# A change to a kernel

A Trainium2 kernel in Tile. Each change is traced through the code before it is run; then its result is given, and at the end why.

## The inputs

From the reference program:

~~~python
D_MODEL = 1024
BATCH = 1
SEQ = 1024
DEPTH = 2
HEAD_DIM = 64
A_WIDTH = D_MODEL // 2
A_HEADS = A_WIDTH // HEAD_DIM
CHUNK = 128
B_WIDTH = D_MODEL // 2
CONV_WIDTH = 31
IN_WIDTH = 2 * A_WIDTH + 2 * B_WIDTH
ATTN_HEADS = D_MODEL // HEAD_DIM
DILATED_PATTERNS = ((128, 1), (512, 4), (2048, 16))
BLOCK = 128
ROPE_THETA = 10000.0
D_FF = 2816
FFN_CONV_WIDTH = 3
EPS = 1e-6
NEG = -1e30
kernel_name = 'hybrid_gmlp_conformer_dilated_attn_block'
_drawn_inputs = setup_inputs
def setup_inputs(seed: int = 0) -> dict:
    key = jax.random.key(seed)
    keys = iter(jax.random.split(key, 32))
    n_even = (DEPTH + 1) // 2
    n_odd = DEPTH // 2
    f32 = jnp.float32
    def nrm(shape, scale):
        return jax.random.normal(next(keys), shape, f32) * scale
    def gain(shape):
        return 1.0 + nrm(shape, 0.02)
    return {
        'x': nrm((BATCH, SEQ, D_MODEL), 1.0),
        'even_norm_g': gain((n_even, D_MODEL)),
        'even_w_in': nrm((n_even, D_MODEL, IN_WIDTH), D_MODEL ** -0.5),
        'even_b_in': nrm((n_even, IN_WIDTH), 0.02),
        'even_v_ln_g': gain((n_even, A_WIDTH)),
        'even_v_ln_b': nrm((n_even, A_WIDTH), 0.02),
        'even_w_s': nrm((n_even, A_HEADS, CHUNK, CHUNK), CHUNK ** -0.5),
        'even_b_s': gain((n_even, A_HEADS, CHUNK)),
        'even_conv_w': nrm((n_even, CONV_WIDTH, B_WIDTH), CONV_WIDTH ** -0.5),
        'even_conv_b': nrm((n_even, B_WIDTH), 0.02),
        'even_conv_ln_g': gain((n_even, B_WIDTH)),
        'even_conv_ln_b': nrm((n_even, B_WIDTH), 0.02),
        'even_w_out': nrm((n_even, A_WIDTH + B_WIDTH, D_MODEL), (A_WIDTH + B_WIDTH) ** -0.5),
        'odd_norm_g': gain((n_odd, D_MODEL)),
        'odd_w_qkv': nrm((n_odd, D_MODEL, 3 * D_MODEL), D_MODEL ** -0.5),
        'odd_w_o': nrm((n_odd, D_MODEL, D_MODEL), D_MODEL ** -0.5),
        'ffn_norm_g': gain((DEPTH, D_MODEL)),
        'ffn_w_up': nrm((DEPTH, D_MODEL, 2 * D_FF), D_MODEL ** -0.5),
        'ffn_conv_w': nrm((DEPTH, FFN_CONV_WIDTH, 2 * D_FF), FFN_CONV_WIDTH ** -0.5),
        'ffn_conv_b': nrm((DEPTH, 2 * D_FF), 0.02),
        'ffn_w_down': nrm((DEPTH, D_FF, D_MODEL), D_FF ** -0.5),
        'final_norm_g': gain((D_MODEL,)),
    }
def setup_inputs(seed=0):
    import zlib
    import numpy as np
    out = dict(_drawn_inputs(seed))
    spreads = {}
    factors = {'even_norm_g': 3.247,
     'even_b_in': 3.333,
     'even_v_ln_g': 8.0,
     'even_v_ln_b': 8.0,
     'even_b_s': 6.438,
     'even_conv_b': 3.103,
     'even_conv_ln_g': 5.223,
     'even_conv_ln_b': 6.072,
     'odd_norm_g': 8.0,
     'ffn_norm_g': 3.229,
     'ffn_conv_b': 3.214,
     'final_norm_g': 2.74}
    for name, (base, spread) in spreads.items():
        noise = np.random.default_rng([zlib.crc32(name.encode()), seed]).standard_normal(out[name].shape)
        drawn = base * np.exp(spread * noise) if base else spread * noise
        out[name] = jnp.asarray(drawn.astype(out[name].dtype))
    for name, factor in factors.items():
        out[name] = (out[name] * factor).astype(out[name].dtype)
    return out
~~~

## The kernel

This version passes the check below. Parts that the changes do not touch are left out, as marked.

~~~python
from collections import deque
from contextlib import ExitStack
import numpy as np
import concourse.bass as bass
import concourse.tile as tile
from concourse import mybir
from concourse.masks import make_identity
from concourse._compat import with_exitstack
F32 = mybir.dt.float32
F32R = mybir.dt.float32r
AF = mybir.ActivationFunctionType
ALU = mybir.AluOpType
P = 128
D = 1024
S = 1024
NT = S // P
KT = D // P
HALF = 512
# ... lines 19 to 37 left out
N_EXTRA2 = 2
V_LAG = 9
V_LOW = 2
MIX_LAG = 8
W_AT = 6
W_DELAY = 6
U_AHEAD = 16
# ... lines 45 to 55 stand in the diff
D_TAIL = 6
RAMP_AT = 56
W_SUMS_FROM = 4
W_SUMS_UP = 9
W_SUMS_AT = 20
START_AT = 8
N_PLAIN = 2
class Ticker:
    def __init__(self):
        self.t = 0
        self.due = {}
        self.hooks = []
    def after(self, n, fn, late=0):
        self.due.setdefault(self.t + n, []).append((late, len(self.due), fn))
    def tick(self, n=1):
        for _ in range(n):
            self.t += 1
            for _, _, fn in sorted(self.due.pop(self.t, []), key=lambda e: e[0]):
                fn()
            for h in self.hooks:
                h()
    def until(self, cond):
        guard = 0
        while not cond():
            self.tick()
            guard += 1
            assert guard < 10000
    def drain(self):
        while self.due:
            self.tick()
class Meter:
    def __init__(self, eng, fixed, per_elem):
        self.eng, self.fixed, self.per_elem = eng, fixed, per_elem
        self.backlog = 0.0
# ... lines 90 to 102 left out
def block_kernel(ctx, tc, io, out):
# ... lines 104 to 108 left out
    tk.hooks.append(lambda: (vec.step(1.28), pool.step(1.3)))
    after, tick = tk.after, tk.tick
# ... lines 111 to 116 left out
    dpool = ctx.enter_context(
        tc.tile_pool(name="dpool", bufs=1, space=bass.MemoryType.DRAM))
    uid = [0]
    def nm(base):
        uid[0] += 1
        return f"{base}_{uid[0]}"
    def stile(shape=(P, D), dt=F32, name="s"):
        return spool.tile(list(shape), dt, tag="s", name=nm(name))
    def bank(name="ps"):
        return pspool.tile([P, HALF], F32, tag="ps", name=nm(name))
    def htile(shape=(P, 2, D), dt=F32R, name="h"):
        return hpool.tile(list(shape), dt, tag="h", name=nm(name))
    def hpair(shape, name):
        t = htile([P, 2, int(np.prod(shape[1:]))], name=name)
# ... lines 131 to 138 left out
    def param(key, shape, l=None):
        t = cpool.tile(list(shape), F32, tag=key, name=nm(key))
        nc.sync.dma_start(t, io[key] if l is None else io[key][l])
        return t
    def f32v(ap):
        return ap.bitcast(F32)
    def hi_of(hi, src):
        nc.scalar.copy(hi, src)
    def lo_of(lo, src, hi, eng=None):
        (eng or vec).tensor_tensor(lo, src, f32v(hi), op=ALU.subtract)
    def split(src, hi, lo, eng=None):
        hi_of(hi, src)
        lo_of(lo, src, hi, eng)
    class Weights:
        def __init__(self, groups):
            self.items = [s for g in groups for s in g]
            self.sizes = [len(g) for g in groups]
            self.gi = 0
            self.nf = 0
            self.raws = deque()
            self.parts = deque()
            self.lo_eng = None
            self.lo_at = 1
        def fetch(self):
            if self.nf < len(self.items):
                raw = stile(name="wr")
                nc.sync.dma_start(raw, self.items[self.nf])
                self.nf += 1
                self.raws.append(raw)
        def split_next(self, now=False):
# ... lines 169 to 172 left out
            raw = self.raws.popleft()
            hi, lo = hpair([P, D], "w")
            hi_of(hi, raw)
            def low():
                lo_of(lo, raw, hi, self.lo_eng)
                self.fetch()
            if now:
                low()
            else:
                after(self.lo_at, low)
            self.parts.append((hi, lo))
        def take(self, spread, delay=0):
            n = self.sizes[self.gi]
            self.gi += 1
            while len(self.parts) < n:
                self.split_next(True)
            ws = [self.parts.popleft() for _ in range(n)]
            if self.gi < len(self.sizes):
                left = self.sizes[self.gi] - len(self.parts)
                for i in range(left):
                    after(1 + delay + i * spread, self.split_next)
            return ws
    def mm3(out_ap, st, mv, first, last):
        nc.tensor.matmul(out_ap, st[0], mv[0], start=first, stop=False)
        nc.tensor.matmul(out_ap, st[0], mv[1], start=False, stop=False)
        nc.tensor.matmul(out_ap, st[1], mv[0], start=False, stop=last)
# ... lines 199 to 212 left out
        inv_sqrt_seed(sm, v, y0)
        inv_sqrt_newton(sm, v, y0, t, y)
    def load_gain(row):
        gb = stile(name="gb")
        nc.sync.dma_start(gb, io["norm_g"][row:row + 1, :].partition_broadcast(P))
        return gb
# ... lines 219 to 228 stand in the diff
            return self.blocks[(t, b)]
        def at(self, t):
            def pick(k, cs=slice(0, HALF)):
                hi, lo = self.block(t, k // 4)
                return hi[:, k % 4, cs], lo[:, k % 4, cs]
            return pick
        def wait(self, t):
            tk.until(lambda: self.done[t] == 4)
            return self.at(t)
        def wait_tile(self, i):
            tk.until(lambda: self.done[i // 4] > i % 4)
            return self.at(i // 4)
# ... lines 241 to 258 left out
    def norm_tile(i, x_t, gb, hT, on_pool, start=False, more=0):
        st = {}
# ... lines 261 to 266 left out
        def d():
            st["ps"] = []
            for b in range(2):
# ... lines 270 to 272 left out
                    nc.tensor.transpose(ps[:, k * P:(k + 1) * P], st["xn"][:, ks], ident)
                st["ps"].append(ps)
        def e():
            c0 = (i % 4) * P
            src = st["ps"]
            if hT.raw is not None:
                hT.raw[i] = r = stile([P, 2, HALF], name="xr")
# ... lines 280 to 285 stand in the diff
                split(v, hh[:, :, c0:c0 + P], hl[:, :, c0:c0 + P])
            hT.done[i // 4] += 1
        if start:
            after(1, a, 3)
            after(2, lambda: st["mean"](), 1)
            after(3, c)
            after(3, d)
# ... lines 293 to 299 left out
    def first_half(hT, ws, outs):
        for q in range(2):
            x = hT.wait_tile(2 * q + 1)
            cs = slice(q * 256, q * 256 + 256)
            for n, (wh, wl) in enumerate(ws):
                whv = wh.rearrange("p (k c) -> p k c", k=KT)
                wlv = wl.rearrange("p (k c) -> p k c", k=KT)
                if q == 0:
                    outs[(n, 0)] = bank("psu")
                for k in range(KT):
                    mm3(outs[(n, 0)][:, cs], (whv[:, k, :], wlv[:, k, :]),
                        x(k, cs), k == 0, k == KT - 1)
                    if k % 4 == 3:
                        yield
    def up_units(hT, ws, outs, done=None, early=False):
        if early:
            yield from first_half(hT, ws, outs)
            for n in range(len(ws)):
                after(1, lambda n=n: done(n, 0))
        for t in range(1 if early else 0, 2):
            x = hT.wait(t)
            for n, (wh, wl) in enumerate(ws):
                whv = wh.rearrange("p (k c) -> p k c", k=KT)
                wlv = wl.rearrange("p (k c) -> p k c", k=KT)
                ps = bank("psu")
                outs[(n, t)] = ps
                for k in range(KT):
                    mm3(ps, (whv[:, k, :], wlv[:, k, :]), x(k), k == 0, k == KT - 1)
                    if k == KT - 1 and done is not None:
                        after(1, lambda n=n, t=t: done(n, t))
                    if k % 2 == 1:
                        yield
    def drive(gen):
        for _ in gen:
            tick()
    def down_units(acts, ws, xs, then=None, to=None, tiles=range(NT)):
        to = to or xs
        n = len(ws)
        for i in tiles:
            for t in range(2):
                sl = slice(t * HALF, (t + 1) * HALF)
                ps = bank("psd")
                for j in range(n):
                    ah, al = acts[j]
                    mm3(ps, (ah(i), al(i)), (ws[j][0][:, sl], ws[j][1][:, sl]),
                        j == 0, j == n - 1)
                    if j % 2 == 1 and j < n - 1:
                        yield
                after(1, lambda i=i, sl=sl, ps=ps: vec.tensor_tensor(
                    to[i][:, sl], ps, xs[i][:, sl], op=ALU.add))
                yield
            if then is not None:
# ... lines 352 to 354 left out
    def tok_view(hi, lo):
        return (lambda i: hi[:, i * P:(i + 1) * P], lambda i: lo[:, i * P:(i + 1) * P])
    def mix(x_src, hT, then, late):
# ... lines 358 to 361 left out
        sides = dpool.tile([NC4, P, S], F32, tag="sides", name="sides")
# ... lines 363 to 375 left out
        def pe_taps():
            hh, hl = pe["h"]
            for t in range(2):
                ps = bank("psk")
                for m in range(PE_TAPS):
                    s = 2 * m
                    o = 0 if t else s
                    rows = slice(t * HALF + o - s, (t + 1) * HALF - s)
                    dh, dl = pe["d"][m]
                    for n, (d, h) in enumerate(((dh, hh), (dh, hl), (dl, hh))):
# ... lines 386 to 389 left out
                    if m % 2 == 1:
                        tick()
                nc.scalar.activation(accs[-1][:, t * HALF:(t + 1) * HALF], ps, AF.Identity,
                                     bias=cb[:, NC4 - 1:NC4])
            conv_todo.extend(pe["taps"])
        def queue_conv(c, h):
            acc = stile(name="acc")
            accs.append(acc)
# ... lines 398 to 402 left out
            else:
                taps = [j for j in taps if j % 2 or j <= CONV_W - 1 - 2 * PE_TAPS]
                pe["h"] = stile(dt=F32R, name="hh"), stile(dt=F32R, name="hl")
                hi_of(pe["h"][0], h)
                after(1, lambda: lo_of(pe["h"][1], h, pe["h"][0]))
            def dma_tap(j):
# ... lines 409 to 411 left out
                if start:
                    pool.memset(t[:, :s], 0.0)
                    nc.scalar.activation(t[:, s:], h[:, :S - s], AF.Copy,
# ... lines 415 to 417 left out
                def add():
                    if start:
                        nc.gpsimd.dma_start(sides[c], t)
                    else:
                        nc.gpsimd.dma_start(sides[c][:, s:], t[:, :S - s], accum_op=ALU.add)
# ... lines 423 to 432 left out
            def dve_tap(j):
                s = CONV_W - 1 - j
                vec.scalar_tensor_tensor(
                    acc[:, s:], h[:, :S - s], cw[:, c, j:j + 1], acc[:, s:],
# ... lines 437 to 445 left out
        def background():
            ready = [c for c in dma_todo if dma_todo[c] and tk.t >= dma_last[c] + DMA_STEPS]
            if ready and tk.t >= max(dma_last.values()) + DMA_PACE:
                c = min(ready, key=lambda c: (dma_last[c], c))
                dma_last[c] = tk.t
                dma_todo[c].popleft()()
            while conv_todo and vec.backlog < slack[0]:
                conv_todo.popleft()()
        tk.hooks.append(background)
        after(DIAG_AT, diagonals)
        for c in range(NC4):
            outs, st = {}, {}
            def done(n, t, c=c, outs=outs, st=st):
                if n != 1:
                    return
                sl = slice(t * HALF, (t + 1) * HALF)
                if t == 0:
                    st["sig"], st["h"] = stile(name="sig"), stile(name="h")
                nc.scalar.activation(st["sig"][:, sl], outs[(1, t)], AF.Sigmoid,
                                     bias=b_in[:, 12 + c:13 + c])
                vec.scalar_tensor_tensor(
                    st["h"][:, sl], outs[(0, t)], b_in[:, 8 + c:9 + c], st["sig"][:, sl],
# ... lines 468 to 470 left out
            drive(up_units(hT, weights.take(3, 0 if c else W_DELAY), outs, done, c == 0))
# ... lines 472 to 476 left out
        vhs = [(stile([P, NT, P], F32R, name="vh"), stile([P, NT, P], F32R, name="vl"))
               for _ in range(NC4)]
        v_pair = {}
        def v_chain(i, ps):
# ... lines 481 to 504 left out
            def d(e):
                for p4 in range(NC4):
                    hi_of(vhs[p4][0][:, i - 1 + e, :], zs[:, e, p4 * P:(p4 + 1) * P])
            def d2(e):
                for p4 in range(NC4):
                    lo_of(vhs[p4][1][:, i - 1 + e, :], zs[:, e, p4 * P:(p4 + 1) * P],
# ... lines 511 to 520 left out
        ws = weights.take(3)
# ... lines 522 to 524 left out
        for i in range(NT):
            if i == PE_TAPS_AT:
                pe_taps()
            x = hT.wait(i // 4)
            cs = slice((i % 4) * P, (i % 4 + 1) * P)
            ps = bank("psv")
            for k in range(KT):
                wh, wl = ws[k // 2]
                sl = slice((k % 2) * AW, (k % 2 + 1) * AW)
                mm3(ps, x(k, cs), (wh[:, sl], wl[:, sl]), k == 0, k == KT - 1)
                if k % 2 == 1:
                    if k == KT - 1:
                        v_chain(i, ps)
                    tick()
# ... lines 539 to 541 left out
        nc.gpsimd.affine_select(
            out=wsT_r, in_=wsT_r, compare_op=ALU.is_ge, fill=0.0, base=0,
            pattern=[[0, A_HEADS], [1, P]], channel_multiplier=-1)
        wsh, wsl = hpair([P, A_HEADS, P], "ws")
        after(4, lambda: hi_of(wsh, wsT_r))
        after(7, lambda: lo_of(wsl, wsT_r, wsh))
        us = {}
        yas = {}
        def mix_pair(c):
            st = {}
            def a():
                vh, vl = vhs[c]
                st["ps"] = []
                for e in range(2):
# ... lines 556 to 560 left out
                    st["ps"].append(ps)
# ... lines 562 to 569 left out
            def d():
                st["pt"] = []
                for t in range(2):
# ... lines 573 to 576 left out
                    st["pt"].append(pt)
            def e():
                u = us[c]
                for t in range(2):
                    sl = slice(t * HALF, (t + 1) * HALF)
                    vec.tensor_tensor(u[:, sl], st["pt"][t], u[:, sl], op=ALU.mult)
                yh, yl = hpair([P, S], "ya")
                hi_of(yh, u)
                after(1, lambda: lo_of(yl, u, yh))
# ... lines 586 to 590 left out
        for c in range(NC4):
            outs = {}
            def done(n, t, c=c, outs=outs):
                if t == 0:
                    us[c] = stile(name="u")
                sl = slice(t * HALF, (t + 1) * HALF)
                nc.scalar.activation(us[c][:, sl], outs[(0, t)], AF.Gelu_apprx_tanh,
# ... lines 598 to 600 left out
            ws = weights.take(2)
            if c < NC4 - 1:
                after(U_NEXT, weights.split_next)
            drive(up_units(hT, ws, outs, done))
        ybs = {}
        def yb_chain(t):
# ... lines 607 to 609 left out
            def turn(q):
# ... lines 611 to 615 left out
                st["ps"].append(ps)
# ... lines 617 to 688 left out
        ws, f = weights.take(4), then(xs)
# ... lines 690 to 695 left out
    class DownOperands:
        A = {"a11": 0, "a12": 1, "a22": 2, "s2": 3, "s3": 4, "s4": 5, "s1": 6}
        B = {"t1": 0, "t3": 1, "t4": 2, "t2": 3}
        def __init__(self, l):
            self.a = dpool.tile([NKP, 7, P, HALF], F32, tag=f"act{l}", name=f"act{l}")
            self.t = dpool.tile([NKP, 4, P, HALF], F32, tag=f"wt{l}", name=f"wt{l}")
            self.w = io["w_down"][l]
            self.rows, self.raw = {}, {}
        def put(self, j, y):
            n = j // 2
            if j % 2 == 0:
                self.rows[n] = y
                nc.sync.dma_start(self.a[n, 0], y[:, 0:HALF])
                return
            a1, a2 = (t.rearrange("p (z c) -> p z c", z=2) for t in (self.rows.pop(n), y))
            self.store(self.a, n, 1, a2)
            def sums():
                pool.tensor_tensor(a2[:, 1, :], a1[:, 1, :], a2[:, 1, :], op=ALU.add)
                pool.tensor_tensor(a1[:, 1, :], a1[:, 0, :], a1[:, 1, :], op=ALU.subtract)
                pool.tensor_tensor(a1[:, 0, :], a2[:, 1, :], a1[:, 0, :], op=ALU.subtract)
                pool.tensor_tensor(a2[:, 0, :], a2[:, 0, :], a1[:, 0, :], op=ALU.subtract)
                after(1, lambda: (self.store(self.a, n, 3, a1), self.store(self.a, n, 5, a2)))
            after(4, sums)
# ... lines 719 to 733 left out
        def load(self, a, b, n):
            t = stile([P, 2, HALF], name="ab")
            nc.sync.dma_start(t[:, 0, :], self.a[n, self.A[a]])
            if b in self.B:
                src = self.t[n, self.B[b]]
            else:
                k, h = 2 * n + int(b[1]) - 1, int(b[2]) - 1
                src = self.w[k * P:(k + 1) * P, h * HALF:(h + 1) * HALF]
            nc.sync.dma_start(t[:, 1, :], src)
            return t
    def up_phase(n_pairs, src, consumer, each=lambda j: None):
        raws = {}
        first = [[] for _ in range(N_PLAIN)]
        def fetch(j):
            if j < n_pairs:
                raws[j] = (stile(name="wr"), stile(name="wr"))
                for n, w in enumerate(src(j)):
# ... lines 751 to 753 left out
        def first_part(j):
            hi, lo = stile(dt=F32R, name="wh"), stile(dt=F32R, name="wl")
            raw = raws[j][len(first[j])]
            hi_of(hi, raw)
            after(1, lambda: lo_of(lo, raw, hi))
            first[j].append((hi, lo))
# ... lines 760 to 764 left out
        def plain(j, hT):
            tk.until(lambda: len(first[j]) == 2)
            cv, outs = consumer(j), {}
            return up_units(hT, first[j], outs, lambda n, t: cv.put(n, t, outs[(n, t)]))
        prep = {}
        def split_s(src, shape=(P, 2, HALF)):
            hi, lo = stile(shape, F32R, name="wh"), stile(shape, F32R, name="wl")
            hi_of(hi, src)
            after(1, lambda: lo_of(lo, src, hi))
            return hi, lo
        def plan(j, lead, early=0):
# ... lines 776 to 783 left out
            def sums():
                g, v = two(raws[j][0]), two(raws[j][1])
                s12, s4 = stile([P, 2, HALF], name="s12"), stile([P, 2, HALF], name="s4")
# ... lines 787 to 795 left out
            def s4_parts():
                hl = stile([P, 2, HALF], F32R, name="w4")
                hi_of(hl[:, 0, :], o["s4r"][:, 0, :])
                after(1, lambda: lo_of(hl[:, 1, :], o["s4r"][:, 0, :], hl[:, 0, :]))
                o["s4"] = hl
            after(lead - 6 - early, gate_parts)
# ... lines 802 to 805 left out
        def product(ps, a, b, first, last):
            (ah, al), (bh, bl) = a, b
            ah, al = view(ah), view(al)
            for k in range(4):
                st, mv = (ah[:, k, :], al[:, k, :]), (bh[:, k, :], bl[:, k, :])
                f, e = first and k == 0, last and k == 3
# ... lines 812 to 815 left out
                if k % 2 == 1:
                    tick()
        T, sums = {}, {}
        tails = deque()
        def t_sums(hT, i):
            r0, r1 = hT.raw[i], hT.raw[i + 4]
# ... lines 822 to 826 left out
        def t_parts(i, m):
            if m not in T:
                T[m] = operand(f"t{m}")
            hi, lo = T[m]
            c = slice(i * P, (i + 1) * P)
            v = sums[i][m].rearrange("p (k t) -> p k t", k=4)
            split(v, hi[:, :, c], lo[:, :, c], pool if m == 4 else None)
        class Pair:
            def __init__(self, j, hT):
                self.hT, self.o, self.cv, self.sn = hT, prep[j], consumer(j), {}
            def part(self, key, e):
                return self.o[key][0][:, e, :], self.o[key][1][:, e, :]
            def snap(self, key):
                self.sn[key] = stile([P, HALF], name="sn")
                nc.scalar.copy(self.sn[key], self.b)
            def p12(self):
# ... lines 843 to 846 left out
                def c11():
                    vec.tensor_tensor(self.a, self.a, self.sn["p1"], op=ALU.add)
                    after(1, lambda: self.cv.put(0, 0, self.a))
# ... lines 850 to 863 left out
            def p4(self):
                tk.until(lambda: "u3" in self.sn)
                product(self.b, self.part("s3", 1), T[4], False, True)
                after(1, lambda: self.cv.put(1, 0, self.b))
                after(2, lambda: self.cv.put(1, 1, self.e))
            def p3(self):
# ... lines 870 to 872 left out
                def c12():
                    vec.tensor_tensor(self.c, self.c, self.sn["u2"], op=ALU.add)
                    after(2, lambda: self.cv.put(0, 1, self.c), 1)
                after(1, c12)
        def run(hT):
# ... lines 878 to 882 left out
            def as_they_come():
                while seen[0] < hT.done[1]:
                    after(3, lambda i=seen[0]: t_sums(hT, i))
                    seen[0] += 1
            tk.hooks.append(as_they_come)
            for j in range(N_PLAIN):
                gens.append(plain(j, hT))
                for _ in range(8):
                    next(gens[j])
                    tick()
            hT.wait(1)
            as_they_come()
            tk.hooks.remove(as_they_come)
            for n, m in enumerate((2, 1, 3, 4)):
# ... lines 897 to 902 left out
            for j in range(N_PLAIN, n_pairs):
                plan(j + 1, 14)
                after(4, lambda j=j: fetch(j + 2))
                each(j)
                p = Pair(j, hT)
                p.p12()
                while tails:
                    tails.popleft()()
                p.p6()
                p.p57()
                tails.extend((p.p4, p.p3))
            return tails
        return start, run
    def ffn_up(l, acts):
# ... lines 917 to 921 left out
        def taps(y, c, before, m, sl):
            for tap in (1, 0):
# ... lines 924 to 926 left out
                if before is not None:
                    vec.scalar_tensor_tensor(
                        y[:, o:o + s], before[:, HALF - s:], w, y[:, o:o + s],
                        op0=ALU.mult, op1=ALU.add)
                vec.scalar_tensor_tensor(
                    y[:, o + s:o + HALF], c[:, :HALF - s], w, y[:, o + s:o + HALF],
                    op0=ALU.mult, op1=ALU.add)
        halves = (slice(0, HALF), slice(HALF, S))
        class Conv:
            def __init__(self, j):
                self.j, self.y, self.c, self.n = j, {}, {}, 0
            def put(self, n, t, c):
                if n not in self.y:
                    self.y[n] = stile(name="y")
                m = self.j + n * NPAIR
                self.c[(n, t)] = c
                base(self.y[n], c, m, halves[t])
                taps(self.y[n], c, self.c.get((n, 0)) if t else None, m, halves[t])
                self.n += 1
                if n == 0 and t == 1:
                    after(3, lambda: nc.scalar.activation(self.y[0], self.y[0], AF.Silu))
                if self.n == 4:
                    after(6, self.gate)
            def gate(self):
                vec.tensor_tensor(self.y[1], self.y[0], self.y[1], op=ALU.mult)
                after(1, lambda: acts.put(self.j, self.y[1]))
        def src(j):
            return [io["w_up"][l, j + n * NPAIR].rearrange("p k c -> p (k c)")
                    for n in range(2)]
        def each(j):
# ... lines 957 to 960 left out
        return up_phase(NPAIR, src, Conv, each)
    def ffn_down(l, acts, x_src, tails, then, late):
# ... lines 963 to 971 left out
        def part(q, n):
            raw = raws.pop((q, n)).rearrange("p z c -> p (z c)")
            if (q, n) in steps[-2:]:
                hi, lo = stile(dt=F32R, name="abh"), stile(dt=F32R, name="abl")
            else:
                hi, lo = hpair([P, D], "ab")
            hi_of(hi, raw)
            after(1, lambda: lo_of(lo, raw, hi))
            ops[(q, n)] = (hi, lo)
        def ahead(n_f, n_p, done):
            while todo_f and len(steps) - len(todo_f) < done + n_f:
                q, n = todo_f.popleft()
                raws[(q, n)] = acts.load(*prods[q][:2], n)
            while todo_p and len(steps) - len(todo_p) < done + n_p:
                part(*todo_p.popleft())
# ... lines 987 to 995 left out
        def one(q, n, i, ps, first, last):
            hi, lo = ops[(q, n)]
            c = slice(i * P, (i + 1) * P)
            for k, (a, b) in enumerate(((hi, hi), (hi, lo), (lo, hi))):
                nc.tensor.matmul(ps, a[:, c], b[:, HALF:D], start=first and k == 0,
                                 stop=last and k == 2, skip_group_check=True)
        def add(i, ps, blocks):
            for p, h in blocks:
                x = xs[4 * p + i][:, h * HALF:(h + 1) * HALF]
                vec.tensor_tensor(x, ps, x, op=ALU.add)
        f = then(xs)
        early = {5: 0, 4: 4} if hasattr(f, "early") else {}
# ... lines 1008 to 1010 left out
        while tails:
            tails.popleft()()
        for q, (_, _, name, new, blocks) in enumerate(prods):
            if new:
                banks[name] = [bank("psd") for _ in range(4)]
# ... lines 1016 to 1020 left out
            for m, (n, i) in enumerate(order):
                if n > seen:
# ... lines 1023 to 1028 left out
                    done = q * NKP + n
                    more = min(max(0, done - RAMP_AT) // 2, D_TAIL - 2)
                    ahead(5 + more, 0, done)
                    ahead(0, 3 + more, done)
                    tk.until(lambda: (q, n) in ops)
                ps = banks[name][i]
                one(q, n, i, ps, new and n == 0, n == NKP - 1)
                if m % 2 == 1:
                    tick()
                if n == NKP - 1:
                    after(1, lambda i=i, ps=ps, to=blocks: add(i, ps, to))
                    if q in early:
                        after(2 + 3 * i, lambda t=early[q] + i: f.early(t, 1))
# ... lines 1042 to 1044 left out
                        after(1, lambda i=i: f(4 + i), 1)
        return xs
    class Attention:
        def __init__(self):
            def dram(name, shape):
                return dpool.tile(list(shape), F32, tag=name, name=name)
            self.k, self.q, self.v = (dram(z + "_dram", [KT, 2, P, S]) for z in "kqv")
            self.l_dram = dram("l_dram", [KT, 16, P])
            self.o_dram = dram("o_dram", [KT, P, S])
            self.sets = {}
            def src(j):
                kind, n = QKV_ORDER[j]
                ms = (KT + n, n) if kind == "kq" else (2 * KT + 2 * n, 2 * KT + 2 * n + 1)
                return [io["w_qkv"][m].rearrange("p k c -> p (k c)") for m in ms]
            def each(j):
                if j == N_PLAIN:
# ... lines 1061 to 1073 stand in the diff
            att = self
            class Take:
                def put(self, n, t, c):
                    if not seen[n]:
                        raw[n] = stile(name="r" + kind)
                    nc.scalar.copy(raw[n][:, t * HALF:(t + 1) * HALF], c)
                    seen[n] += 1
                    if seen[n] == 2:
                        if kind == "kq":
                            att.rotate(raw[n], (att.q if n else att.k)[m])
                        else:
                            att.turn_v(raw[n], 2 * m + n)
            return Take()
        def rotate(self, raw, dst):
            st = {}
            def swap():
                st["sw"] = sw = stile(name="sw")
                for b in range(4):
                    a = b ^ 1
                    nc.sync.dma_start(sw[32 * b:32 * b + 32, :], raw[32 * a:32 * a + 32, :])
            def m2():
                vec.tensor_tensor(st["sw"], st["sw"], self.sin, op=ALU.mult)
            def m1():
                vec.tensor_tensor(raw, raw, self.cos, op=ALU.mult)
            def add():
                vec.tensor_tensor(raw, raw, st["sw"], op=ALU.add)
            def hi():
                st["h"] = stile(dt=F32R, name="rh")
                hi_of(st["h"], raw)
            def lo():
                st["l"] = stile(dt=F32R, name="rl")
                lo_of(st["l"], raw, st["h"])
# ... lines 1106 to 1112 left out
            after(8, hi)
            after(9, lo)
            after(10, store)
        def turn_v(self, raw, hp):
            v2 = [stile([P, NT, P], F32R, name="v2") for _ in range(2)]
            def half(t):
                pv = bank("pv")
                for i in range(4):
                    c = (4 * t + i) * P
                    nc.tensor.transpose(pv[:, i * P:(i + 1) * P], raw[:, c:c + P], ident)
# ... lines 1123 to 1129 left out
                after(1, ev)
            def store():
                for e in range(2):
                    nc.sync.dma_start(self.v[hp, e],
                                      f32v(v2[e].rearrange("p t c -> p (t c)")))
            after(2, lambda: half(0))
            after(4, lambda: half(1))
# ... lines 1137 to 1154 stand in the diff
            lsum = {}
            def scores(hp, e, qi, p):
                n = P * (qi + 1)
                if hp not in lsum:
                    lsum[hp] = smpool.tile([P, 16], F32, tag="lsum", name=nm("lsum"), bufs=2)
                sm = smpool.tile([P, 8], F32, tag="sma", name=nm("sma"))
                k, qs, _ = sets[hp]
                k, qs = k[:, e, :], [q[:, e, qi * P:(qi + 1) * P] for q in qs]
                pss = []
                cut = n - 256 if HALF < n < HALF + 256 else HALF
                for a, w in ((0, min(n, cut)), (cut, n - cut)):
                    if w <= 0:
                        continue
                    ws = max(w, 256)
                    ps = bank("pss")
                    for z in range(2):
                        nc.tensor.matmul(ps[:, :ws], qs[z], k[:, a:a + ws],
                                         start=z == 0, stop=z == 1)
                    pss.append((a, w, ps))
                def top():
                    for a, w, ps in pss:
                        vec.tensor_tensor_reduce(
                            out=p[:, a:a + w], in0=ps[:, :w],
                            in1=mask[:, S - n + a:S - n + a + w],
# ... lines 1179 to 1181 left out
                def ex():
                    c = e * 8 + qi
                    m = 0 if n <= HALF else 1
# ... lines 1185 to 1191 left out
            first = {}
            for gi, (hp, e, j, g) in enumerate(steps):
                first.setdefault((hp, e, j), gi)
            s_at = {}
            for (hp, e, j), gi in first.items():
                s_at.setdefault(gi - LEAD, []).append((hp, e, j, 0))
                s_at.setdefault(gi - LEAD + 1, []).append((hp, e, j, 1))
            ptiles = {}
            def do_scores(hp, e, j, odd):
                n0, n1 = P * (2 * j + 1), P * (2 * j + 2)
                if not odd:
                    if n0 + n1 <= S:
# ... lines 1204 to 1207 left out
                elif ptiles[(hp, e, j)][1] is None:
# ... lines 1209 to 1211 left out
            def diag_tiles():
                for _ in range(VLAG):
                    tt = stile([P, 2, HALF], F32R, name="ttd")
                    pool.memset(f32v(tt[:, :, 0:P]), 0.0)
                    diag.append(tt)
# ... lines 1217 to 1219 left out
            def turn(hp, e, j, g):
# ... lines 1221 to 1226 left out
                else:
                    tt = stile([P, 2, HALF], F32R, name="tt")
                tts[(hp, e, j, g)] = tt
                c = 0
                for n, kb in enumerate(key_order(j, g)):
# ... lines 1232 to 1237 left out
                after(1, lambda: hi_of(tt[:, 0, c:], pt[:, c:]))
                after(2, lambda: lo_of(tt[:, 1, c:], pt[:, c:], tt[:, 0, c:]))
            def key_order(j, g):
                return (2 * g + 1, 2 * g) if g == j else (2 * g, 2 * g + 1)
            def value(hp, e, j, g):
                v2 = sets[hp][2][:, e]
# ... lines 1244 to 1251 left out
                for n, kb in enumerate(key_order(j, g)):
# ... lines 1253 to 1257 left out
                if j in (2, 1) and g == j:
                    if hp not in outs_o:
                        outs_o[hp] = [stile(name="o") for _ in range(2)]
                    def ev():
                        for z in range(2):
                            o = outs_o[hp][z][e * HD:(e + 1) * HD,
                                              half * HALF:(half + 1) * HALF]
# ... lines 1265 to 1268 left out
            def finish_pair(hp):
# ... lines 1270 to 1283 left out
                def d():
                    st["r"] = r = stile(name="r")
                    for e in range(2):
                        src = l_dram[hp, 8 * e:8 * e + 8, :].rearrange("a b -> (a b)")
                        nc.sync.dma_start(r[e * HD:(e + 1) * HD, :], src.partition_broadcast(HD))
# ... lines 1289 to 1302 left out
            def o_split(hp, o):
                oh, ol = hpair([P, S], "o")
# ... lines 1305 to 1307 left out
            def fetch(hp, w):
                t = stile(name="wr" if w else "ot")
                nc.sync.dma_start(t, io["w_o"][hp * P:(hp + 1) * P, :] if w else o_dram[hp])
                def parts():
                    if not w:
                        o_split(hp, t)
                        return
                    hi, lo = hpair([P, D], "w")
                    hi_of(hi, t)
                    after(1, lambda: lo_of(lo, t, hi))
                    w_o[hp] = (hi, lo)
                after(6, parts)
            def group(n, pace=3):
                todo = [(k, w) for k in O_GROUPS[n] for w in (True, False)
                        if w or k < KT - 1]
                for m, (k, w) in enumerate(todo):
                    after(1 + pace * m, lambda k=k, w=w: fetch(k, w))
            def ready(ks):
                return all(k in o_acts and k in w_o for k in ks)
# ... lines 1327 to 1333 stand in the diff
                    xs = {}
                    for i in range(2):
                        x_load(xs, i)
                    def store(i, xs=xs):
                        nc.sync.dma_start(x_dram[i * P:(i + 1) * P, :], xs.pop(i))
                    for i in range(NT):
                        if i + 2 < NT:
                            x_load(xs, i + 2)
# ... lines 1342 to 1348 stand in the diff
                while state["done"] < state["want"] and not state["end"]:
                    got = next(fill, "end")
                    if got == "end":
                        state["end"] = True
                    elif got == "wait":
# ... lines 1354 to 1369 stand in the diff
                    after(2 * VLAG + 2, lambda hp=hp: self.load_set(hp + 1))
                for a in s_at.get(gi, ()):
                    do_scores(*a)
                feed(O_RATES[hp] / 2)
                tick()
                turn(*step)
                feed(O_RATES[hp] / 2)
                if gi >= VLAG:
                    value(*steps[gi - VLAG])
                tick()
            for step in steps[-VLAG:]:
                feed(1)
                tick(2)
                value(*step)
            while not state["end"]:
                feed(1)
                tick()
# ... lines 1387 to 1401 left out
        w_in = [io["w_in"][m].rearrange("p k c -> p (k c)") for m in range(16)]
        g = [[w_in[8 + c], w_in[12 + c]] for c in range(NC4)]
        g += [[io["w_v"][k] for k in range(4)]]
        g += [[w_in[c]] for c in range(NC4)]
        return g + [rows(io["w_out"], ks) for ks in ((0, 1), (2, 3), (4, 5, 6, 7))]
    gain_row = {"mix": 0, "attn": 1, "ffn0": 2, "ffn1": 3}
    x_drams = {ph: dpool.tile([S, D], F32, tag=f"x_{ph}", name=f"x_{ph}")
# ... lines 1409 to 1415 stand in the diff
                nc.sync.dma_start(x_drams[ph][i * P:(i + 1) * P, :], xs[i])
            return f
        return hT, then
    def final(xs):
        gb = load_gain(4)
        st = {}
        def square(i, h):
# ... lines 1423 to 1426 left out
            sl = slice(h * HALF, (h + 1) * HALF)
# ... lines 1428 to 1432 left out
        def f(i):
# ... lines 1434 to 1439 left out
            def fin():
                inv_sqrt_newton(sm, col(1), col(2), col(3), col(4))
                for t in range(2):
                    sl = slice(t * HALF, (t + 1) * HALF)
# ... lines 1444 to 1449 left out
        f.early = square
        return f
    weights = Weights(mix_groups())
    hT = Normed()
    xs = []
    for i in range(NT):
        xt = stile(name="x0")
        nc.sync.dma_start(xt, io["x"][i * P:(i + 1) * P, :])
        xs.append(xt)
# ... lines 1459 to 1474 left out
    tk.until(lambda: hT.done[0] >= 2 and len(weights.parts) == 2)
    weights.lo_eng = None
    class Next:
        def __init__(self, ph):
            self.ph = ph
        def then(self, xs):
            self.hT, mk = norm_into(self.ph)
# ... lines 1482 to 1488 left out
    def attn_start():
        up["attn"] = Attention()
        up["attn"].start()
    nxt = Next("ffn0")
    mix(io["x"], hT, nxt.then, lambda: ffn_start(0))
    tails = up[0][1](nxt.hT)
    nxt = Next("attn")
    ffn_down(0, acts[0], x_drams["ffn0"], tails, nxt.then, attn_start)
    att, hT = up["attn"], nxt.hT
    att.project(hT)
    nxt = Next("ffn1")
    att.run(x_drams["attn"], nxt.then, lambda: ffn_start(1))
    tails = up[1][1](nxt.hT)
    ffn_down(1, acts[1], x_drams["ffn1"], tails, final, lambda: None)
    tk.drain()
def shape_constants():
    d = np.arange(P)[:, None] + (S - P) - np.arange(S)[None, :]
# ... lines 1506 to 1510 left out
    ang = np.arange(S, dtype=np.float32)[None, :] * inv[:, None]
# ... lines 1512 to 1550 left out
def kernel(**inputs):
    import concourse.bacc as _bacc
    from concourse.bass_utils import run_bass_kernel_spmd as _run
# ... lines 1554 to 1562 left out
    out = nc.dram_tensor("out_0_dram", (S, D), F32, kind="ExternalOutput").ap()
# ... lines 1564 to 1566 left out
    return r.results[0]["out_0_dram"].reshape(1, S, D)
~~~

## The check

Each version is built for the chip and then run in the instruction-level simulator with its race detector on. The run must end, and the outputs must be finite and agree with the reference within bounds. A version can fail by a data race, a semaphore race, a deadlock, NaN or inf, wrong values, a read of memory that it has not written, or a refusal by the build. The simulator fills memory that was never written with NaN and refuses most reads of bytes that still belong to an earlier tile. Tile gives a tile its slot at its first write; tiles of one tag take their slots in the order in which the code first writes them, while other ready work may be reordered; a deadlock over slots is found when the kernel is built. The race detector takes semaphore waits and drains, with what follows from them, as order. Queue order serves between TensorE's matmuls and transposes, except in the row-tile case below; on another engine it does not order a compute instruction's write after an earlier compute instruction's read, whatever the distance. It also counts as data races, when nothing orders them, two engines on one PSUM bank and 32-partition quadrant, reads included; two matmuls from different row tiles of one tiling mode into one bank and quadrant; and two Pool instructions in which different Q7 cores both read or both write the same 16 partitions, the cores being counted from each operand's start partition. A wait on an engine's compute instruction covers its earlier compute instructions. Most reads of SBUF or PSUM bytes last written under another tensor's name are refused, padding included.

## Change 1, to the kernel above

~~~diff
--- before.py
+++ after.py
@@ -45,11 +45,13 @@
 U_NEXT = 2
 V_SLACK = 2.5
 QKV_ORDER = (("v", 0), ("v", 1), ("kq", 0), ("kq", 1), ("kq", 2), ("kq", 3),
-             ("v", 2), ("kq", 4), ("kq", 5), ("kq", 6), ("kq", 7), ("v", 3))
+             ("kq", 4), ("kq", 5), ("kq", 6), ("kq", 7), ("v", 2), ("v", 3))
 LEAD = 6
 VLAG = 3
-SET_AT = 6
-O_RATES = (0, 0, 0.3, 0.3, 0.3, 0.4, 0.4, 0.4)
+SET_AT = 11
+LATE_SPLIT = 6
+LATE_FIRST = 6
+O_RATES = (0.25, 0.25, 0.3, 0.3, 0.3, 0.4, 0.4, 0.4)
 H_TILES = 14
 S_TILES = 23
 NKP = NPAIR // 2
@@ -219,10 +221,11 @@
     def operand(name):
         return tuple(htile([P, 4, HALF], name=name + z) for z in "hl")
     class Normed:
-        def __init__(self, raw=False):
+        def __init__(self, raw=False, keep=None):
             self.blocks = {}
             self.done = [0, 0]
             self.raw = {} if raw else None
+            self.keep = keep
         def block(self, t, b):
             if (t, b) not in self.blocks:
                 self.blocks[(t, b)] = operand("hT")
@@ -280,6 +283,8 @@
                 for b, ps in enumerate(src):
                     nc.scalar.copy(r[:, b, :], ps)
                 src = [r[:, b, :] for b in range(2)]
+                if hT.keep is not None and i >= 4:
+                    nc.sync.dma_start(hT.keep[i - 4], src[0])
             for b, ps in enumerate(src):
                 hh, hl = hT.block(i // 4, b)
                 v = ps.rearrange("p (k t) -> p k t", k=4)
@@ -1061,13 +1066,45 @@
                     self.cos, self.sin = (stile(name=k) for k in ("cos", "sin"))
                     nc.sync.dma_start(self.cos, io["cos"])
                     nc.sync.dma_start(self.sin, io["sin"])
-                if j == len(QKV_ORDER) - 1:
+                if j == len(QKV_ORDER) - 2:
                     self.mask = stile(name="mask")
                     nc.sync.dma_start(self.mask, io["mask"])
                     after(SET_AT, lambda: self.load_set(0))
-            self.start, self.products = up_phase(len(QKV_ORDER), src, self.heads, each)
+                    after(2, self.late_weights)
+            self.start, self.products = up_phase(len(QKV_ORDER) - 1, src, self.heads, each)
+            self.src = src
         def project(self, hT):
+            self.hT = hT
             self.tails = self.products(hT)
+        def late_weights(self):
+            self.late_w = []
+            def one(src):
+                raw = stile(name="wr")
+                nc.sync.dma_start(raw, src)
+                def parts():
+                    hi, lo = stile(dt=F32R, name="wh"), stile(dt=F32R, name="wl")
+                    hi_of(hi, raw)
+                    after(1, lambda: lo_of(lo, raw, hi))
+                    self.late_w.append((hi, lo))
+                after(4, parts)
+            for n, w in enumerate(self.src(len(QKV_ORDER) - 1)):
+                after(1 + 2 * n, lambda w=w: one(w))
+        def late_block(self):
+            raw = htile([P, 4, HALF], F32, "hr")
+            nc.sync.dma_start(raw, self.hT.keep.rearrange("i p c -> p i c"))
+            def parts():
+                hi, lo = self.hT.blocks[(1, 0)] = operand("hT")
+                v = raw.rearrange("p i (k t) -> p k i t", k=4)
+                hv, lv = (z.rearrange("p k (i t) -> p k i t", i=4) for z in (hi, lo))
+                for k in range(4):
+                    after(2 * k + 1, lambda k=k: hi_of(hv[:, k], v[:, k]))
+                    after(2 * k + 2, lambda k=k: lo_of(lv[:, k], v[:, k], hv[:, k]))
+            after(LATE_SPLIT, parts)
+        def late_units(self):
+            j = len(QKV_ORDER) - 1
+            outs, cv = {}, self.heads(j)
+            yield from up_units(self.hT, self.late_w, outs,
+                                lambda n, t: cv.put(n, t, outs[(n, t)]))
         def heads(self, j):
             kind, m = QKV_ORDER[j]
             raw, seen = {}, [0, 0]
@@ -1137,18 +1174,25 @@
         def load_set(self, hp):
             if hp >= KT:
                 return
-            k, q1, q2, v = (htile([P, 2, S], name=z) for z in ("k", "q", "q", "v"))
+            st = {}
             def load(t, z, src):
                 nc.sync.dma_start(f32v(t[z * HD:(z + 1) * HD, :, :]),
                                   src.rearrange("(e p) s -> p e s", e=2))
-            for z in range(2):
-                load(q1, z, self.q[hp, 0])
-            for z in range(2):
-                load(k, z, self.k[hp, z])
-            for z in range(2):
-                load(q2, z, self.q[hp, 1])
-            nc.sync.dma_start(f32v(v), self.v[hp].rearrange("e p s -> p e s"))
-            self.sets[hp] = k, (q1, q2), v.rearrange("p e (t c) -> p e t c", c=P)
+            def first():
+                st["q1"], st["k"] = htile([P, 2, S], name="q"), htile([P, 2, S], name="k")
+                for z in range(2):
+                    load(st["q1"], z, self.q[hp, 0])
+                for z in range(2):
+                    load(st["k"], z, self.k[hp, z])
+            def second():
+                q2, v = htile([P, 2, S], name="q"), htile([P, 2, S], name="v")
+                for z in range(2):
+                    load(q2, z, self.q[hp, 1])
+                nc.sync.dma_start(f32v(v), self.v[hp].rearrange("e p s -> p e s"))
+                self.sets[hp] = (st["k"], (st["q1"], q2),
+                                 v.rearrange("p e (t c) -> p e t c", c=P))
+            first()
+            after(2, second)
         def run(self, x_dram, then, late):
             sets, mask = self.sets, self.mask
             o_dram, l_dram = self.o_dram, self.l_dram
@@ -1327,7 +1371,8 @@
             def x_load(xs, i):
                 xs[i] = stile(name="x")
                 nc.sync.dma_start(xs[i], x_dram[i * P:(i + 1) * P, :])
-            def out_units():
+            def units():
+                yield from self.late_units()
                 for n, ks in enumerate(O_GROUPS[:-1]):
                     while not ready(ks):
                         yield "wait"
@@ -1342,7 +1387,7 @@
                         yield from down_units([o_acts[k] for k in ks], [w_o[k] for k in ks],
                                               xs, store, tiles=[i])
                     after(1, lambda n=n: group(n + 1, 3 if n else 2))
-            fill = out_units()
+            fill = units()
             state = {"done": 0, "want": 0.0, "end": False}
             def feed(n):
                 state["want"] += n
@@ -1354,16 +1399,18 @@
                         state["want"] = state["done"]
                         break
                     state["done"] += 1
-            tails = self.tails
             diag_tiles()
+            while self.tails:
+                self.tails.popleft()()
+            self.late_block()
+            for _ in range(LATE_FIRST):
+                feed(1)
+                tick()
             for gi in range(-LEAD, 0):
                 for a in s_at.get(gi, ()):
                     do_scores(*a)
-                if tails:
-                    tails.popleft()()
-                else:
-                    tick(2)
-            assert not tails
+                feed(1)
+                tick(2)
             for gi, step in enumerate(steps):
                 hp = step[0]
                 if gi % 20 == 0:
@@ -1409,7 +1456,8 @@
                for ph in ("ffn0", "attn", "ffn1")}
     def norm_into(ph):
         gb = load_gain(gain_row[ph])
-        hT = Normed(True)
+        hT = Normed(True, dpool.tile([4, P, HALF], F32, tag="keep", name="keep")
+                    if ph == "attn" else None)
         def then(xs):
             def f(i):
                 norm_tile(i, xs[i], gb, hT, i < NORM_POOL, more=2 * (ph == "ffn1"))
~~~

### Trace

**Step 1. The hunks.**
- Constants: `QKV_ORDER` moves `("v", 2)` to entry 10 with `("v", 3)` at 11; `SET_AT` 6→11; new `LATE_SPLIT = 6`, `LATE_FIRST = 6`; the first two `O_RATES` go 0→0.25.
- `Normed`: new field `keep`, a DRAM tile or None.
- `norm_tile.e`: for i ≥ 4, a DMA of `src[0]` ([P, 512] of the "s" tile `xr`) to `keep[i - 4]`.
- `Attention`: mask, set load and `late_weights` run at j = 10; `up_phase` gets 11 pairs. `late_weights` makes two raws and four "s" parts. `late_block` makes an "h" tile `hr` and two "h" tiles as the new block (1, 0). `late_units` runs `up_units`, with "ps" banks.
- `load_set`: the same four "h" tiles in two parts, two ticks apart, in order q, k, q, v.
- `out_units` becomes `units`, with the late units in front.
- `run`: tails are popped first, then `late_block()`, six feeds with one tick each, then the lead loop with `feed(1)`, `tick(2)`.
- `norm_into`: DRAM tile `keep` [4, P, 512] for "attn" only.

**Step 2. Pair counts.** Do all twelve entries get processed? `for j in range(N_PLAIN, n_pairs)` with 2 and 11 ends at j = 10, which is `len(QKV_ORDER) - 2`, so mask, set and late weights are triggered there. Entry 11 is taken by `late_units` through `self.heads(j)`. `fetch` has `if j < n_pairs`. `plan(j + 1, 14)` is called with 11 at the end; its opening lines are left out. The same kind of call past the end existed with 12 pairs, but the guard itself cannot be read, so nothing rests on it.

**Step 3. Operands of `keep`.** `src = [r[:, b, :] for b in range(2)]` makes `src[0]` [P, 512] in SBUF, the evacuated copy, so the DMA does not touch PSUM. Tiles 4 to 7 go to `keep[0..3]`. The reload `rearrange("i p c -> p i c")` fills `hr` [P, 4, 512], 8 KiB per partition, with unit last step and partitions in dim 0. `raw.rearrange("p i (k t) -> p k i t", k=4)` gives `v[:, k]` as [P, 4, 128], and `hi` as "p k (i t)" gives the same shape. Column t of tile i lands at i·128 + t, as `c0 = (i % 4) * P` does in the original split. Layout and content agree. The DRAM write and reload go through one tile, so the reload is ordered after the four writes.

**Step 4. "h" slots.** `H_TILES` is 14. During the Winograd-like products T holds 4 × 2 = 8 tiles, leaving 6 for blocks (0,0), (0,1), (1,1). Block (1,0) can then have no place, which explains the reload. Does the reload find slots? At j = 10 the ticks run p12 (4), old tails (4), p6 (2), p57 (4). `SET_AT` = 11 falls in p57, after t2's last use: two slots for q and k. The second part, at 13, takes the slots that p57 frees. After the tails all T slots fall free: 6 + 4 + `hr` 1 + new block 2 = 13 ≤ 14. `load_set(1)` comes after `2 * VLAG + 2` = 8 ticks, at gi = 4, and needs 4 more. Those wait for `hT` to be released by the last late matmuls.

Are these late matmuls written before set 1 is needed? Twelve feeds precede gi = 0; unit 13 falls at gi = 0 (12.125 > 12), 14 at gi = 4, 15 at gi = 8, 16 at gi = 12. If a set spans 20 steps, as `gi % 20` suggests, the scores of hp 1 are written from gi = 14. No cycle appears in the printed lines.

**Step 5. Late weights.** Who fills `late_w` before the first unit? `after(2)` then raws at 3 and 5, splits at 7 and 9, low parts at 8 and 10, counted from `each(10)`. The pair takes about 14 ticks before `run`, so both entries exist and are written before unit 1.

**Step 6. The new block (1, 0) against its readers.** Let T0 be the tick count when `late_block()` is called. `after(LATE_SPLIT, parts)` runs `parts` inside the tick to T0+6. It then schedules
`after(2 * k + 1, lambda k=k: hi_of(hv[:, k], v[:, k]))` and `after(2 * k + 2, ...lo_of...)`:
- k = 0: hi T0+7, lo T0+8
- k = 1: hi T0+9, lo T0+10
- k = 2: hi T0+11, lo T0+12
- k = 3: hi T0+13, lo T0+14

Readers: `up_units` yields at `k % 2 == 1`, four units per (t, n), each two values of k. Units 1–4 are (t=0, n=0), 5–8 (t=0, n=1), 9 is (t=1, n=0) with k = 0, 1, and 10 is the same with k = 2, 3. `hT.wait(1)` returns without a tick, since `done[1]` is already 4. `feed(1)` runs exactly one unit, because the yield is None and `done` rises by one.
- `LATE_FIRST` loop: units 1–6 at T0 to T0+5, ending at T0+6.
- gi = −6: unit 7 at T0+6. gi = −5: unit 8 at T0+8.
- gi = −4: unit 9 at T0+10. It reads k = 0, 1, whose last write was in the tick to T0+10. Covered.
- gi = −3: unit 10 at T0+12. It reads k = 2 (written by T0+12) and k = 3, whose hi is written at T0+13 and lo at T0+14.

**Step 7. Could something move the clock?** A tick inside `do_scores` would help, but the printed parts of `do_scores` and `scores` only allocate, issue matmuls and define deferred functions; some lines of both are left out. The old loop supplied its ticks itself through tails or `tick(2)`. No line seen adds a tick.

**Step 8. Effect.** `pick(3)` returns `hi[:, 3, cs]` of the new tile. The k = 0 to 2 slices gave the tile its slot, but the fourth 512 columns were not written under its name. Tile takes dependencies from the written order, so the later `hi_of` is held as a write after this read; no reordering can put it first. The slot belonged to an earlier "h" tile, whose bytes are still in that quarter. Units at gi = −2 and −1 (k = 4–7) use block (1, 1) and are sound; n = 1's units from gi = 0 come after T0+14.

**Step 9. Weighing.** The slot order closes as far as printed, and the layout closes. The certain fault, on every schedule, is unit 10 reading k = 3 of block (1, 0), hi and lo, one and two ticks before the split writes them. The forecast is a refused read of bytes that belong to an earlier tile, met before any output value is compared. The remaining doubt is an unseen tick in the omitted lines.

Verdict before the run: it reads memory that it has not written, or goes out of bounds (chance of passing: 12 in 100).

### Result

The version read memory that it had not written, or went out of bounds.

~~~text
RuntimeError: Attempt to read data for sbuf tensor hTh_1363_9664 (id: 1051) accessed memory that's potentially conflicting with
  - t3h_1106_8125 (line 130, id: 839)
~~~

## Trying a fix

Steps 6 and 8 found it: `hTh` is the `hi` of the new block (1, 0), and `t3h` is the earlier "h" tile whose bytes fill its unwritten k = 3 quarter when unit 10 reads. The repair must put the k = 3 splits before T0+12; `LATE_SPLIT` alone moves them.

~~~diff
--- before.py
+++ after.py
@@ -50,5 +50,5 @@
 VLAG = 3
 SET_AT = 11
-LATE_SPLIT = 6
+LATE_SPLIT = 3
 LATE_FIRST = 6
 O_RATES = (0.25, 0.25, 0.3, 0.3, 0.3, 0.4, 0.4, 0.4)
~~~

With 3, the splits run from T0+4 to T0+11: k = 1 is whole at T0+8, before unit 9 at T0+10, and k = 3 at T0+11, before unit 10 at T0+12. The order of first writes among "h" tiles stays `hr`, `hi`, `lo`, so 13 of 14 slots still serve. The splits wait earlier for the reload, a small risk of a slot deadlock. A fault in the late v path or in the values, hidden so far, is the larger doubt. Chance of passing: 84 in 100.

The patched version passed the check.

The run confirms that issuing the splits three ticks sooner cures the fault: the read now follows the writes in program order. The patched version was not run on a chip. It gives up three ticks allowed for the reload, and the order still rests on tick counts; `hT.done[1]`, which `hT.wait(1)` tests, is another place to mend. The forecast's "k = 1 is whole at T0+8" is false: its low part falls at T0+7. Its demand that the k = 3 splits come "before T0+12" asks one tick too much: with `LATE_SPLIT = 4` the low part of k = 3 would fall in the tick to T0+12, which by the same clock still precedes unit 10.

## Why change 1 failed

The deciding rule comes from the check's terms: a tile has its slot from its first write, and most reads of bytes not yet written under its name are refused. Before the change, `hT.done[i // 4] += 1` stood after the splits in `e()`, so `hT.wait` covered them; the reload kept the old count. The fault would also give wrong values on a chip (not run): by the code, that matmul multiplies stale data into `outs[(0, 1)]`.

The trace in hindsight. Steps 6 and 8 decided it, and they hold. The message names the tile and not the instruction, so that unit 10 is the reader comes from the clock of step 6.

One sentence of step 4 is false: the four tiles of set 1 need not wait for "the last late matmuls". In the printed lines the four t = 0 tiles of `hT` are last read by units 1 to 8, the last of them at T0+8, so their slots come free well before units 13 to 16.

The tick counts of step 4 ("p12 (4)", "p57 (4)") and step 5's "about 14 ticks" rested on left-out lines. Step 7's open doubt, an extra tick inside `do_scores`, is made unlikely by the first result. The patched version leaves the order of `load_set` and the `keep` reload as they were, so its pass agrees with step 3 and with step 4's finding of no slot cycle.

To carry over. When a change fills a tile in pieces through timed callbacks and a separately paced generator reads it, tabulate the tick of every piece's write against the tick of the unit that reads it, down to the last piece. The first piece already gives the tile its slot, so a read ahead of a late piece meets an earlier tile's bytes or memory that was never written.
